# A change to a kernel

A Trainium2 kernel in raw Bass. Each change is traced through the code before it is run; then its result is given, and at the end why.

## The inputs

From the reference program:

~~~python
D_MODEL = 1024
BATCH = 1
SEQ = 1024
DEPTH = 1
MIX_WIDTH = D_MODEL
ATT_WIDTH = MIX_WIDTH // 2
SSD_WIDTH = MIX_WIDTH - ATT_WIDTH
DA_HEADS = 4
DA_HEAD_DIM = ATT_WIDTH // (2 * DA_HEADS)
DA_V_DIM = 2 * DA_HEAD_DIM
ROPE_THETA = 10000.0
Q_BLOCK = 128
SSD_HEAD_DIM = 64
SSD_HEADS = SSD_WIDTH // SSD_HEAD_DIM
SSD_GROUPS = 2
SSD_STATE = 128
SSD_CONV = 4
SSD_CHUNK = 128
PEER_HEADS = 8
PEER_NKEYS = 128
PEER_EXPERTS = PEER_NKEYS * PEER_NKEYS
PEER_TOPK = 16
PEER_DKEY = 256
PEER_TOKEN_BLOCK = 128
LN_EPS = 1e-5
RMS_EPS = 1e-5
QK_COLS = DA_HEADS * 2 * DA_HEAD_DIM
V_COLS = DA_HEADS * DA_V_DIM
SSD_BC = SSD_GROUPS * SSD_STATE
CONV_CH = SSD_WIDTH + 2 * SSD_BC
SPLIT_SIZES = [QK_COLS, QK_COLS, V_COLS, SSD_WIDTH, CONV_CH, SSD_HEADS]
IN_COLS = sum(SPLIT_SIZES)
kernel_name = 'hymba_diffattn_ssd_peer_deepnorm'
~~~

The reference program's inputs, by name, type and shape:

~~~text
x: float32 [1, 1024, 1024]
positions: int32 [1, 1024]
w_in: float32 [1, 1024, 3080]
w_out: float32 [1, 1024, 1024]
lambda_q1: float32 [1, 64]
lambda_k1: float32 [1, 64]
lambda_q2: float32 [1, 64]
lambda_k2: float32 [1, 64]
subln_g: float32 [1, 128]
conv_w: float32 [1, 4, 1024]
conv_b: float32 [1, 1024]
dt_bias: float32 [1, 8]
a_log: float32 [1, 8]
d_skip: float32 [1, 8]
ssd_norm_g: float32 [1, 512]
ln1_g: float32 [1, 1024]
ln1_b: float32 [1, 1024]
peer_wq: float32 [1, 1024, 2048]
peer_keys: float32 [1, 8, 2, 128, 128]
peer_u: float32 [1, 16384, 1024]
peer_v: float32 [1, 16384, 1024]
ln2_g: float32 [1, 1024]
ln2_b: float32 [1, 1024]
~~~

## The kernel

This version passes the check below. Parts that the changes do not touch are left out, as marked.

~~~python
import math
from contextlib import ExitStack
import numpy as np
import concourse.bass as bass
from concourse import mybir
F32 = mybir.dt.float32
U32 = mybir.dt.uint32
I32 = mybir.dt.int32
ALU = mybir.AluOpType
ACT = mybir.ActivationFunctionType
AX = mybir.AxisListType
P = 128
ATT = SSD = 512
DA_HEADS = 4
DA_DIM = 64
DA_V = 128
HALF = DA_DIM // 2
SSD_HEADS = 8
SSD_DIM = 64
CONV = 4
LAMBDA_INIT = 0.8 - 0.6 * math.exp(-0.3 * 0)
RMS_EPS = 1e-5
FAR = -1.0e30
INV_FREQ = np.float32(10000.0) ** (-np.arange(0, DA_DIM, 2, dtype=np.float32) / np.float32(DA_DIM))
TURN = 2 * math.pi
TURN_PARTS = (6.28125, 2029 * 2.0 ** -20, TURN - 6.28125 - 2029 * 2.0 ** -20)
PI_BELOW = 3.1415925
ROUND = 1.5 * 2.0 ** 23
D = 1024
T = 1024
NT = T // P
KC = D // P
HEADS = 8
NKEYS = 128
DKEY = 256
TOPK = 16
SLOTS = HEADS * TOPK
RING = 8
DIAGS = 8
LAG = 6
FIRST_HEADS = HEADS - LAG
FIRST_SLOTS = FIRST_HEADS * TOPK
U_FIRST_RING = 4
NORM_AT = 4
ALPHA = 2.0 ** 0.25
LN_EPS = 1e-5
NEG = -3.0e38
class Choice:
    def __init__(self, sb, tag):
        def buf(name, shape, dt=F32):
            return sb(name + tag, shape, dt)
        self.val = buf("val", [P, 2, TOPK])
        self.idx = buf("idx", [P, 2, TOPK], U32)
# ... lines 54 to 65 left out
def choose_experts(vec, dve, b, scores, ids, sc_done, sc_free, top_free, top_ready):
    dve.wait_ge(sc_done, 1).then_inc(sc_done, -1)
    for c in range(2):
        s = scores[:, c * NKEYS:(c + 1) * NKEYS]
        vec.max(b.val[:, c, 0:8], s)
    dve.drain()
    for c in range(2):
# ... lines 73 to 76 left out
    for c in range(2):
        vec.max(b.val[:, c, 8:16], b.work[:, c, :])
    dve.drain()
    for c in range(2):
        vec.max_index(b.idx[:, c, 8:16], b.val[:, c, 8:16], b.work[:, c, :])
    vec.tensor_tensor(b.cand[:], b.val[:, 0, :].unsqueeze(2).broadcast_to([P, TOPK, TOPK]),
                      b.val[:, 1, :].unsqueeze(1).broadcast_to([P, TOPK, TOPK]), ALU.add)
    dve.drain()
    vec.tensor_copy(b.idx_f[:], b.idx[:])
    dve.wait_ge(top_free, 1).then_inc(top_free, -1)
    flat = b.cand[:].rearrange("p a b -> p (a b)")
    rest = b.work[:].rearrange("p c n -> p (c n)")
    vec.max(b.top[:, 0:8], flat)
    dve.drain()
    vec.max_index(b.pos[:, 0:8], b.top[:, 0:8], flat)
    vec.match_replace(rest, b.top[:, 0:8], flat, NEG)
    dve.drain()
    vec.max(b.top[:, 8:16], rest)
    vec.tensor_scalar(b.neg_max[:], b.top[:, 0:1], -1.0, None, ALU.mult)
    dve.drain().then_inc(top_ready, 1)
# ... lines 97 to 103 left out
    full = [P, 2, TOPK, TOPK]
    vec.tensor_tensor(b.onehot[:], b.ab_f[:].unsqueeze(3).broadcast_to(full),
                      b.iota16[:].unsqueeze(1).unsqueeze(1).broadcast_to(full), ALU.is_equal)
    dve.drain()
    vec.tensor_tensor(b.onehot[:], b.onehot[:], b.idx_f[:].unsqueeze(2).broadcast_to(full), ALU.mult)
    dve.drain()
    vec.tensor_reduce(b.picked[:], b.onehot[:], AX.X, ALU.add)
    dve.drain()
    return vec.scalar_tensor_tensor(out=ids, in0=b.picked[:, 0, :],
                                    scalar=float(NKEYS), in1=b.picked[:, 1, :], op0=ALU.mult, op1=ALU.add)
def build_mixer(nc, x, x_t, positions, w_in, w_out, lambdas, subln_g, conv_w, conv_b, dt_bias, a_log,
                d_skip, ssd_norm_g, ln1_g, ln1_b, x1_dram, x1t_dram, peer_wq, keys_t, peer_u,
                ids_first, exp_first, coef_first, kept):
    vec, act_, mm = nc.vector, nc.scalar, nc.tensor
    with ExitStack() as ctx:
        def sb(name, shape, dt=F32, to=None):
            return (to or ctx).enter_context(nc.sbuf_tensor(name, shape, dt))
        def sem(name):
            return kept.enter_context(nc.semaphore(name))
        def handshake(name):
            return ctx.enter_context(nc.semaphore(name))
        bank = [ctx.enter_context(nc.psum_tensor(f"bank{i}", [P, 512], F32)) for i in range(4)]
        wide = [ctx.enter_context(nc.psum_tensor(f"wide{i}", [P, 1024], F32)) for i in range(2)]
# ... lines 127 to 145 left out
        xbc = sb("xbc", [P, KC, CONV - 1 + T], to=scan)
        dt_raw = sb("dt_raw", [P, NT * SSD_HEADS], to=scan)
        w_dt = sb("w_dt", [P, KC, SSD_HEADS], to=scan)
        cw = sb("cw", [P, KC, CONV], to=scan)
        cb = sb("cb", [P, KC], to=scan)
# ... lines 151 to 161 left out
        prod = sb("prod", [P, 2, ATT // 2], to=scan)
        per_head = [P, NT, SSD_HEADS]
        xs = sb("xs", [P, SSD], to=scan)
        bcs = sb("bcs", [P, 4 * P], to=scan)
        xd = sb("xd", [P, SSD], to=scan)
        xd_end = sb("xd_end", [P, SSD], to=scan)
        decay_in = sb("decay_in", [P, SSD_HEADS, P], to=scan)
        decays = sb("decays", [P, SSD_HEADS, P], to=scan)
        state = sb("state", [P, SSD], to=scan)
        ys = sb("ys", [P, SSD], to=scan)
        sq = sb("sq", [P, SSD], to=scan)
        ss = sb("ss", [P, 2], to=scan)
        rs = sb("rs", [P, 2], to=scan)
        norm_g = sb("norm_g", [P, SSD], to=scan)
        bias_dt = sb("bias_dt", [P, SSD_HEADS], to=scan)
        log_a = sb("log_a", [P, SSD_HEADS], to=scan)
        skip = sb("skip", [P, SSD_HEADS], to=scan)
        e_dt, u_dt, l_dt, dt, a, cs, ecs, dec, etot = (
            sb(n, per_head, to=scan) for n in ("e_dt", "u_dt", "l_dt", "dt", "a", "cs", "ecs", "dec", "etot"))
        chunk_in = [sem(f"chunk_in{i}") for i in range(KC)]
        w_landed = [sem(f"w_landed{i}") for i in range(2)]
        w_free = sem("w_free")
        dt_in = sem("dt_in")
        small_in = sem("small_in")
        act_group = sem("act_group")
        dve_group = sem("dve_group")
        bank_free = [sem(f"bank_free{i}") for i in range(2)]
        dt_by_heads = sem("dt_by_heads")
        dt_copied = sem("dt_copied")
        dt_done = sem("dt_done")
        xbc_ready = sem("xbc_ready")
        conv_ready = sem("conv_ready")
        conv_free = sem("conv_free")
        turns_ready = sem("turns_ready")
        trig_ready = sem("trig_ready")
        lam_ready = sem("lam_ready")
        lam_exped = sem("lam_exped")
        roped_ready = sem("roped_ready")
        roped_free = sem("roped_free")
        vecs_in = sem("vecs_in")
        prep = sem("prep")
        prep_pe = sem("prep_pe")
        exp_done = sem("exp_done")
        prep_act = sem("prep_act")
        cs_done = sem("cs_done")
        xt_done = sem("xt_done")
        xt_free = sem("xt_free")
        z_ready = sem("z_ready")
        state_for_pe = sem("state_for_pe")
        bc_done = sem("bc_done")
        bc_free = sem("bc_free")
        l_in_ready = sem("l_in_ready")
        l_in_free = sem("l_in_free")
        l_done = sem("l_done")
        l_free = sem("l_free")
# ... lines 217 to 219 left out
        decays_ready = sem("decays_ready")
        chunk_free = sem("chunk_free")
        xd_ready = sem("xd_ready")
        mixed_ready = sem("mixed_ready")
        st_done = sem("st_done")
        y_done = sem("y_done")
        y_banks_free = sem("y_banks_free")
        ss_ready = sem("ss_ready")
        rs_ready = sem("rs_ready")
        XT, BC, L, YO, ST, YD = bank[2], bank[3], bank[4], bank[5], bank[6], bank[7]
        flat = "p c h -> p (c h)"
        dt_t = decay_in[0:SSD_HEADS, :, :].rearrange("p h l -> p (h l)")
        def by_head(v):
            return v.unsqueeze(2).broadcast_to([P, SSD_HEADS, SSD_DIM])
        def heads(v):
            return v[:].rearrange("p (h d) -> p h d", d=SSD_DIM)
        blocks = [("xbc", 2048), ("xbc", 2560), ("z", 1536), ("v", 1024), ("k", 512), ("q", 0)]
        steps = 4 * NT
        def stage(step, lag):
            c, rest = divmod(step - 2 - lag, 3)
            return c if rest == 0 and 0 <= c < NT else None
        with nc.Block() as block:
            @block.sync
            def _(sp):
                def load(dst, n, c):
                    return sp.dma_start(dst, w_in[c * P:(c + 1) * P, blocks[n][1]:blocks[n][1] + 512])
# ... lines 246 to 259 left out
            def _(pool):
# ... lines 261 to 275 left out
                pool.wait_ge(step, 1).then_inc(step, -1)
                pool.wait_ge(prep, 1).then_inc(prep, -1)
                for c in range(NT):
                    pool.wait_ge(l_in_free, 1).then_inc(l_in_free, -1)
                    pool.tensor_tensor(decay_in[:], a[:, c, :].unsqueeze(2).broadcast_to([P, SSD_HEADS, P]),
                                       upper[:].unsqueeze(1).broadcast_to([P, SSD_HEADS, P]), ALU.mult).then_inc(l_in_ready, 1)
                    if c:
                        pool.wait_ge(ss_ready, 1).then_inc(ss_ready, -1)
# ... lines 284 to 287 left out
            def _(pe):
                pe.wait_ge(const_ready, 4)
                def channels(c, i):
                    return xbc[:, i, CONV - 1 + c * P:CONV - 1 + (c + 1) * P]
                def turn(n):
                    pe.wait_ge(roped_ready, 1).then_inc(roped_ready, -1)
                    pe.wait_ge(xt_free, 1).then_inc(xt_free, -1)
                    for h in range(DA_HEADS):
                        last = mm.transpose(XT[:, h * P:(h + 1) * P], roped[:, n % 2, h * P:(h + 1) * P], ident[:])
                    last.then_inc(xt_done, 1)
                def decay_half(i):
                    pe.wait_ge(l_free, 1).then_inc(l_free, -1)
                    mm.matmul(L[:], ones[:], decay_in[:, 4 * i:4 * i + 4, :].rearrange("p h l -> p (h l)"), start=True, stop=False)
                    mm.matmul(L[:], ident[:], mask_sl[:].rearrange("p h l -> p (h l)"), start=False, stop=True).then_inc(l_done, 1)
                def scan_stages(s):
                    if (c := stage(s, 3)) is not None:
                        pe.wait_ge(mixed_ready, 1).then_inc(mixed_ready, -1)
                        for h in range(SSD_HEADS):
                            last = mm.matmul(YD[:, h * SSD_DIM:(h + 1) * SSD_DIM], decays[:, h, :], xd[:, h * SSD_DIM:(h + 1) * SSD_DIM],
                                             start=True, stop=True)
                        last.then_inc(y_done, 1)
                    if (c := stage(s, 0)) is not None:
                        pe.wait_ge(xt_free, 1).then_inc(xt_free, -1)
                        for i in range(4):
                            last = mm.transpose(XT[:, i * P:(i + 1) * P], channels(c, i), ident[:])
                        last.then_inc(xt_done, 1)
                        pe.wait_ge(bc_free, 1).then_inc(bc_free, -1)
                        for g in range(2):
                            mm.transpose(BC[:, g * P:(g + 1) * P], channels(c, 4 + g), ident[:])
                        for g in range(2):
                            last = mm.matmul(BC[:, (2 + g) * P:(3 + g) * P], channels(c, 4 + g), channels(c, 6 + g), start=True, stop=True)
                        last.then_inc(bc_done, 1)
                        pe.wait_ge(l_in_ready, 1).then_inc(l_in_ready, -1)
                        decay_half(0)
                    if (c := stage(s, 1)) is not None:
                        decay_half(1)
                        pe.wait_ge(y_banks_free, 1).then_inc(y_banks_free, -1)
                        pe.wait_ge(state_for_pe, 1).then_inc(state_for_pe, -1)
                        for g in range(2):
                            mm.matmul(YO[:, g * 256:(g + 1) * 256], channels(c, 6 + g), state[:, g * 256:(g + 1) * 256], start=True, stop=True)
                    if (c := stage(s, 2)) is not None:
                        pe.wait_ge(xd_ready, 1).then_inc(xd_ready, -1)
                        pe.wait_ge(bcs_for_pe, 1).then_inc(bcs_for_pe, -1)
                        for g in range(2):
                            last = mm.matmul(ST[:, g * 256:(g + 1) * 256], bcs[:, g * P:(g + 1) * P], xd_end[:, g * 256:(g + 1) * 256],
                                             start=True, stop=True)
                        last.then_inc(st_done, 1)
                group = 0
                for n, (kind, _) in enumerate(blocks):
                    slot = n % 2
                    if n:
                        pe.wait_ge(w_landed[slot], 16).then_inc(w_landed[slot], -16)
                    for i in range(8):
                        s = group - 2 * NT
                        if n == 1 and i == 4:
                            pe.wait_ge(dt_copied, 1).then_inc(dt_copied, -1)
                            for t in range(NT):
                                last = mm.transpose(BC[:, t * SSD_HEADS:(t + 1) * SSD_HEADS], dt_t[:, t * P:(t + 1) * P],
                                                    ident[0:SSD_HEADS, 0:SSD_HEADS])
                            last.then_inc(dt_done, 1)
                        if s == 1:
                            pe.wait_ge(prep_pe, 1).then_inc(prep_pe, -1)
                            mm.matmul(YD[:, 0:64], upper[:], a[:].rearrange(flat), start=True, stop=True)
                            mm.matmul(YD[:, 64:128], ones[:], a[:].rearrange(flat), start=True, stop=True).then_inc(cs_done, 1)
                        scan_stages(s)
                        b = group % 2
                        pe.wait_ge(bank_free[b], 1).then_inc(bank_free[b], -1)
                        for c in range(KC):
                            if n == 0 and i == 0:
                                pe.wait_ge(chunk_in[c], 32)
                            if kind == "xbc":
                                lhs = w_ring[:, slot, c, (i // 2) * P:(i // 2 + 1) * P]
                                rhs = xt[:, c, (i % 2) * 512:(i % 2 + 1) * 512]
                            else:
                                lhs, rhs = xt[:, c, i * P:(i + 1) * P], w_ring[:, slot, c, :]
                            last = mm.matmul(bank[b][:], lhs, rhs, start=(c == 0), stop=(c == KC - 1))
                            if n and i == 0 and c == 0:
                                last.then_inc(w_free, 1)
                        last.then_inc(dve_group if kind in "kq" else act_group, 1)
                        group += 1
                        if kind in "kq" and (kind == "q" or i):
                            turn((kind == "q") * 8 + i - 1)
                    if n == 0:
                        pe.wait_ge(dt_in, 16).then_inc(dt_in, -16)
                        for half, out in enumerate((BC, L)):
                            for c in range(KC):
                                last = mm.matmul(out[0:SSD_HEADS, :], w_dt[:, c, :], xt[:, c, half * 512:(half + 1) * 512],
                                                 start=(c == 0), stop=(c == KC - 1))
                        last.then_inc(dt_by_heads, 1)
# ... lines 377 to 379 left out
            def _(act):
                act.dma_start(pos_i[:], positions).then_inc(small_in, 16)
                for i in range(4):
                    act.dma_start(lam_in[:, i, :], lambdas[i].partition_broadcast(P)).then_inc(small_in, 16)
                act.dma_start(cw[:], conv_w).then_inc(small_in, 16)
                act.dma_start(cb[:], conv_b).then_inc(small_in, 16)
                act.dma_start(w_dt[:], w_in[:, 3072:3072 + SSD_HEADS].rearrange("(c p) n -> p c n", p=P)).then_inc(dt_in, 16)
                for dst, src in ((bias_dt, dt_bias), (log_a, a_log), (skip, d_skip), (norm_g, ssd_norm_g)):
                    act.dma_start(dst[:], src.partition_broadcast(P)).then_inc(vecs_in, 16)
                for free in (*bank_free, xt_free, l_free):
                    act.sem_inc(free, 1)
                act.wait_ge(small_in, 16 * 7)
                act.wait_ge(vecs_in, 64)
                act.wait_ge(turns_ready, 1).then_inc(turns_ready, -1)
                act_.activation(trig[:], trig[:], ACT.Sin).then_inc(trig_ready, 1)
                act.wait_ge(lam_ready, 1).then_inc(lam_ready, -1)
                act_.activation(lam_exp[:], lam_dot[:], ACT.Exp).then_inc(lam_exped, 1)
                def smooth(ch):
                    act.wait_ge(conv_ready, 1).then_inc(conv_ready, -1)
                    act_.activation(xbc[:, ch, CONV - 1:], conv[:], ACT.Silu, bias=cb[:, ch:ch + 1])
                    act.drain().then_inc(conv_free, 1)
                def evacuate(dst, func, group):
                    act.wait_ge(act_group, 1).then_inc(act_group, -1)
                    act_.activation(dst, bank[group % 2][:], func).then_inc(bank_free[group % 2], 1)
                for ch in range(KC):
                    for half in range(2):
                        at = CONV - 1 + half * 512
                        evacuate(xbc[:, ch, at:at + 512], ACT.Copy, 2 * ch + half)
                    act.drain().then_inc(xbc_ready, 1)
                    if ch == KC // 2 - 1:
                        act.wait_ge(dt_by_heads, 1).then_inc(dt_by_heads, -1)
                        for half, src in enumerate((BC, L)):
                            act_.activation(dt_t[:, half * 512:(half + 1) * 512], src[0:SSD_HEADS, :], ACT.Copy)
                        act.drain().then_inc(dt_copied, 1)
                    if ch:
                        smooth(ch - 1)
                smooth(KC - 1)
                def keep_turned(n):
                    act.wait_ge(xt_done, 1).then_inc(xt_done, -1)
                    act.sem_inc(roped_free, 1)
                    dst = (k_t if n < NT else q_t)[:, :, (n % NT) * P:(n % NT + 1) * P]
                    act_.activation(dst, XT[:].rearrange("p (h n) -> p h n", h=DA_HEADS), ACT.Copy).then_inc(xt_free, 1)
                def dt_exponentials():
                    act.wait_ge(prep_act, 1).then_inc(prep_act, -1)
                    act_.activation(e_dt[:], e_dt[:], ACT.Exp)
                    act_.activation(log_a[:], log_a[:], ACT.Exp)
                    act.drain().then_inc(exp_done, 1)
                    act.wait_ge(prep_act, 1).then_inc(prep_act, -1)
                    act_.activation(l_dt[:], u_dt[:], ACT.Ln).then_inc(exp_done, 1)
                def decay_exponentials(c, i):
                    act.wait_ge(l_done, 1).then_inc(l_done, -1)
                    for h in range(4 * i, 4 * i + 4):
                        act_.activation(decays[:, h, :], L[:, (h % 4) * P:(h % 4 + 1) * P], ACT.Exp, bias=cs[:, c, h:h + 1])
                    act.drain().then_inc(l_free, 1)
                    act.sem_inc(decays_ready, 1)
                for s in range(steps):
                    if s == 0:
                        dt_exponentials()
                    if s == 1:
                        act.wait_ge(prep_act, 1).then_inc(prep_act, -1)
                        act_.activation(ecs[:], cs[:], ACT.Exp)
                        act_.activation(dec[:], dec[:], ACT.Exp)
                        act_.activation(etot[:], etot[:], ACT.Exp)
                        act.drain().then_inc(exp_done, 1)
                        act.wait_ge(prep_act, 1).then_inc(prep_act, -1)
                    if (c := stage(s, 0)) is not None:
                        act.wait_ge(xt_done, 1).then_inc(xt_done, -1)
                        act.wait_ge(chunk_free, 1).then_inc(chunk_free, -1)
                        act_.activation(xs[:], XT[:], ACT.Copy)
                        act.drain().then_inc(xt_free, 1)
                        act.sem_inc(xs_ready, 1)
                        act.wait_ge(bc_done, 1).then_inc(bc_done, -1)
                        act_.activation(bcs[:], BC[:], ACT.Copy)
                        act.drain().then_inc(bc_free, 1)
                        act.sem_inc(bcs_for_pe, 1)
                        decay_exponentials(c, 0)
                    if (c := stage(s, 1)) is not None:
                        decay_exponentials(c, 1)
                        act.sem_inc(l_in_free, 1)
                    if s < NT:
                        evacuate(z[:, s, :], ACT.Silu, s)
# ... lines 461 to 468 left out
            def _(dve):
# ... lines 470 to 479 left out
                full = [P, NT, HALF]
                vec.tensor_tensor(ang[:], pos_f[:].unsqueeze(2).broadcast_to(full), freq[:].unsqueeze(1).broadcast_to(full), ALU.mult)
                dve.drain()
                for i, quarter in enumerate((0.25, 0.0)):
                    t, n = trig[:, i], whole[:]
                    vec.tensor_scalar(n, ang[:], 1 / TURN, quarter, ALU.mult, ALU.add)
                    dve.drain()
                    vec.tensor_scalar(n, n, ROUND, None, ALU.add)
                    dve.drain()
                    vec.tensor_scalar(n, n, ROUND, None, ALU.subtract)
                    dve.drain()
                    vec.tensor_copy(t, ang[:])
                    for part in TURN_PARTS:
                        dve.drain()
                        vec.scalar_tensor_tensor(out=t, in0=n, scalar=-part, in1=t, op0=ALU.mult, op1=ALU.add)
                    dve.drain()
                    vec.tensor_scalar(t, t, quarter * TURN, PI_BELOW, ALU.add, ALU.min)
                    dve.drain()
                    vec.tensor_scalar(t, t, -PI_BELOW, None, ALU.max)
                dve.drain().then_inc(turns_ready, 1)
                dve.wait_ge(lam_exped, 1).then_inc(lam_exped, -1)
                vec.tensor_tensor(lam[:], lam_exp[:, 0:1], lam_exp[:, 1:2], ALU.subtract)
                dve.drain()
                vec.tensor_scalar(minus_lam[:], lam[:], LAMBDA_INIT, -1.0, ALU.add, ALU.mult)
                for ch in range(KC):
                    dve.wait_ge(xbc_ready, 1).then_inc(xbc_ready, -1)
                    dve.wait_ge(conv_free, 1).then_inc(conv_free, -1)
                    vec.tensor_scalar(conv[:], xbc[:, ch, 0:T], cw[:, ch, 0:1], None, ALU.mult)
                    for i in range(1, CONV):
                        dve.drain()
                        vec.scalar_tensor_tensor(out=conv[:], in0=xbc[:, ch, i:i + T], scalar=cw[:, ch, i:i + 1],
                                                 in1=conv[:], op0=ALU.mult, op1=ALU.add)
                    dve.drain().then_inc(conv_ready, 1)
                dve.wait_ge(dt_done, 1).then_inc(dt_done, -1)
                vec.tensor_copy(dt_raw[:], BC[:, 0:NT * SSD_HEADS])
                dve.drain().then_inc(bc_free, 1)
                dve.wait_ge(trig_ready, 1).then_inc(trig_ready, -1)
                dve.sem_inc(roped_free, 2)
                vec.memset(state[:], 0.0).then_inc(state_for_pe, 1)
                dve.sem_inc(l_in_free, 1)
                dve.sem_inc(chunk_free, 1)
                dve.sem_inc(y_banks_free, 1)
                dve.wait_ge(vecs_in, 64)
                raw = dt_raw[:].rearrange("p (c h) -> p c h", h=SSD_HEADS)
                vec.tensor_tensor(raw, raw, bias_dt[:].unsqueeze(1).broadcast_to(per_head), ALU.add)
                dve.drain()
                vec.tensor_scalar(u_dt[:], raw, -1.0, None, ALU.mult)
                dve.drain()
                vec.tensor_tensor(e_dt[:], raw, u_dt[:], ALU.min)
                dve.drain().then_inc(prep_act, 1)
                dve.wait_ge(exp_done, 1).then_inc(exp_done, -1)
                vec.tensor_scalar(u_dt[:], e_dt[:], 1.0, None, ALU.add)
                dve.drain().then_inc(prep_act, 1)
                vec.tensor_scalar(dt[:], u_dt[:], -1.0, None, ALU.add)
                dve.drain()
                vec.tensor_tensor(e_dt[:], e_dt[:], dt[:], ALU.subtract)
                dve.wait_ge(exp_done, 1).then_inc(exp_done, -1)
                vec.reciprocal(u_dt[:], u_dt[:])
                dve.drain()
                vec.tensor_tensor(e_dt[:], e_dt[:], u_dt[:], ALU.mult)
                vec.tensor_scalar(dt[:], raw, 0.0, None, ALU.max)
                dve.drain()
                vec.tensor_tensor(dt[:], dt[:], e_dt[:], ALU.add)
                dve.drain()
                vec.tensor_tensor(dt[:], dt[:], l_dt[:], ALU.add)
                vec.tensor_scalar(log_a[:], log_a[:], -1.0, None, ALU.mult)
                dve.drain()
                vec.tensor_tensor(a[:], dt[:], log_a[:].unsqueeze(1).broadcast_to(per_head), ALU.mult)
                dve.drain().then_inc(prep, 1)
                dve.sem_inc(prep_pe, 1)
                dve.wait_ge(cs_done, 1).then_inc(cs_done, -1)
                both = YD[:, 0:128].rearrange("p (k c h) -> p k c h", k=2, h=SSD_HEADS)
                vec.tensor_copy(cs[:], both[:, 0])
                vec.tensor_copy(etot[:], both[:, 1])
                dve.drain()
                vec.tensor_tensor(dec[:], etot[:], cs[:], ALU.subtract)
                dve.drain().then_inc(prep_act, 1)
                dve.wait_ge(exp_done, 1).then_inc(exp_done, -1)
                vec.tensor_scalar(cs[:], cs[:], -1.0, None, ALU.mult)
                dve.drain().then_inc(prep_act, 1)
                def rope(n):
                    t, b = n % NT, n % 2
                    dve.wait_ge(dve_group, 1).then_inc(dve_group, -1)
                    src = bank[b][:].rearrange("p (g two n) -> p g two n", two=2, n=HALF)
                    dst = roped[:, n % 2, :].rearrange("p (g two n) -> p g two n", two=2, n=HALF)
                    part = [P, 2 * DA_HEADS, HALF]
                    cos = trig[:, 0, t, :].unsqueeze(1).broadcast_to(part)
                    sin = trig[:, 1, t, :].unsqueeze(1).broadcast_to(part)
                    p0, p1 = (prod[:, i, :].rearrange("p (g n) -> p g n", n=HALF) for i in range(2))
                    dve.wait_ge(roped_free, 1).then_inc(roped_free, -1)
                    vec.tensor_tensor(p0, src[:, :, 1, :], sin, ALU.mult)
                    vec.tensor_tensor(p1, src[:, :, 0, :], sin, ALU.mult)
                    vec.tensor_tensor(dst[:, :, 0, :], src[:, :, 0, :], cos, ALU.mult)
                    vec.tensor_tensor(dst[:, :, 1, :], src[:, :, 1, :], cos, ALU.mult)
                    dve.drain().then_inc(bank_free[b], 1)
                    vec.tensor_tensor(dst[:, :, 0, :], dst[:, :, 0, :], p0, ALU.subtract)
                    vec.tensor_tensor(dst[:, :, 1, :], dst[:, :, 1, :], p1, ALU.add)
                    dve.drain().then_inc(roped_ready, 1)
                for s in range(steps):
                    if (c := stage(s, 3)) is not None:
# ... lines 580 to 583 left out
                        vec.tensor_tensor(ys[:], ys[:], YD[:], ALU.add)
                        dve.drain().then_inc(y_banks_free, 1)
                        dve.sem_inc(chunk_free, 1)
                        vec.tensor_tensor(ys[:], ys[:], sq[:], ALU.add)
                        dve.drain()
# ... lines 589 to 597 left out
                    if (c := stage(s, 0)) is not None:
                        dve.wait_ge(xs_ready, 1).then_inc(xs_ready, -1)
                        vec.tensor_tensor(heads(xd), heads(xs), by_head(dt[:, c, :]), ALU.mult)
                        dve.drain()
                        vec.tensor_tensor(heads(xd_end), heads(xd), by_head(dec[:, c, :]), ALU.mult)
                        dve.drain().then_inc(xd_ready, 1)
                    for g in range(2):
                        if (c := stage(s, 1 + g)) is not None:
                            dve.wait_ge(decays_ready, 1).then_inc(decays_ready, -1)
                            vec.tensor_tensor(decays[:, 4 * g:4 * g + 4, :], decays[:, 4 * g:4 * g + 4, :],
                                              bcs[:, (2 + g) * P:(3 + g) * P].unsqueeze(1).broadcast_to([P, 4, P]), ALU.mult)
                            if g:
                                dve.drain().then_inc(mixed_ready, 1)
                    if (c := stage(s, 2)) is not None:
                        dve.wait_ge(st_done, 1).then_inc(st_done, -1)
                        vec.tensor_tensor(heads(state), heads(state), by_head(etot[:, c, :]), ALU.mult)
                        dve.drain()
                        vec.tensor_tensor(state[:], state[:], ST[:], ALU.add)
                        dve.drain().then_inc(state_for_pe, 1)
                    if (c := stage(s, 4)) is not None:
                        dve.wait_ge(rs_ready, 1).then_inc(rs_ready, -1)
# ... lines 619 to 706 left out
        SC, TP, PV, OP = wide, bank[0:2], bank[2], bank[3]
        items = NT * DA_HEADS
        CHOICE = 15
        last_step = items - 1 + 12
        def choice(n, lag):
            g, rest = divmod(n - CHOICE - lag, DA_HEADS)
            return g if rest == 0 and 0 <= g < HEADS // 2 else None
        def products(n):
            def count(k):
                if k < CHOICE + 7:
                    return 0
                return (2, 2, 3, 4)[k % DA_HEADS]
            done = sum(count(k) for k in range(n))
            return range(min(done, FIRST_SLOTS), min(done + count(n), FIRST_SLOTS))
        def tail(n, lag):
            t, rest = divmod(n - lag, DA_HEADS)
            return t if rest == 0 and 0 <= t < NT else None
        with nc.Block() as block:
            @block.sync
# ... lines 726 to 728 left out
                def load_pair(g):
                    part = slice(g * 2 * DKEY, (g + 1) * 2 * DKEY)
                    sp.dma_start(wq_pair[:], peer_wq[:, part].rearrange("(c p) n -> p c n", p=P)).then_inc(wq_in, 16)
                    sp.dma_start(keys_pair[:], keys_t[:, part]).then_inc(wq_in, 16)
# ... lines 733 to 780 left out
            def _(pe):
                def scores(n):
                    t, h = divmod(n, DA_HEADS)
                    keys = (t + 1) * P
                    for c in range(2):
                        rows = slice(c * DA_DIM, (c + 1) * DA_DIM)
                        pe.wait_ge(sc_free[c], 1).then_inc(sc_free[c], -1)
                        for k0 in range(0, keys, 512):
                            k1 = min(keys, k0 + 512)
                            diagonal = k1 == keys
                            last = mm.matmul(SC[c][:, k0:k1], q_t[rows, h, t * P:(t + 1) * P], k_t[rows, h, k0:k1],
# ... lines 792 to 795 left out
                def turn(n):
                    t = n // DA_HEADS
                    pe.wait_ge(w_ready, 1).then_inc(w_ready, -1)
                    for h2 in range(t // 4 + 1):
                        pe.wait_ge(t_free[h2], 1).then_inc(t_free[h2], -1)
                        for k in range(4 * h2, min(4 * h2 + 4, t + 1)):
                            last = mm.transpose(TP[h2][:, (k % 4) * P:(k % 4 + 1) * P], probs0[:, n % 3, k * P:(k + 1) * P], ident[:])
                        last.then_inc(t_done[h2], 1)
                def weigh(n):
                    t, h = divmod(n, DA_HEADS)
                    if h == 0:
                        pe.wait_ge(pv_free, 1).then_inc(pv_free, -1)
                    pe.wait_ge(wt_ready, 1).then_inc(wt_ready, -1)
                    for k in range(t + 1):
                        last = mm.matmul(PV[:, h * P:(h + 1) * P], wt[:, n % 2, k, :], val[:, k, h * P:(h + 1) * P],
                                         start=(k == 0), stop=(k == t))
                    if h == DA_HEADS - 1:
                        last.then_inc(pv_done, 1)
                for n in range(last_step + 1):
# ... lines 815 to 846 left out
                    if (t := tail(n, 10)) is not None:
                        if t == 0:
                            pe.wait_ge(w_out_in, 32)
                        pe.wait_ge(mix_ready, 1).then_inc(mix_ready, -1)
                        for half in range(2):
                            if half == 0 and choice(n, 3) is not None:
                                pe.wait_ge(pair_for_pe, 1).then_inc(pair_for_pe, -1)
                            else:
                                pe.wait_ge(op_free, 1).then_inc(op_free, -1)
                            for c in range(KC):
                                last = mm.matmul(OP[:], mix_t[:, c, :], w_ring[:, half, c, :],
                                                 start=(c == 0), stop=(c == KC - 1))
                            last.then_inc(op_done, 1)
# ... lines 860 to 868 left out
            def _(act):
# ... lines 870 to 873 left out
                for n in range(last_step + 1):
                    if n < items:
                        keys = (n // DA_HEADS + 1) * P
                        for c in range(2):
                            act.wait_ge(mx_ready[c], 1).then_inc(mx_ready[c], -1)
                            act_.activation((probs0[:, n % 3] if c == 0 else probs1[:, n % 2])[:, 0:keys], SC[c][:, 0:keys], ACT.Exp, bias=mx[:, n % 2, c:c + 1],
                                            scale=DA_DIM ** -0.5, accum_out=rsum[:, n % 3, c:c + 1])
                            act.drain().then_inc(sc_free[c], 1)
                        act.sem_inc(probs_ready, 1)
                    for which in range(2):
                        if (g := choice(n, 6 + which)) is not None:
                            act.wait_ge(top_ready, 1).then_inc(top_ready, -1)
                            act_.activation(exp_first[:, (2 * g + which) * TOPK:(2 * g + which + 1) * TOPK], b.top[:], ACT.Exp,
                                            bias=b.neg_max[:, 0:1]).then_inc(top_free, 1)
                    if 2 <= n < items + 2:
                        m = n - 2
                        t = m // DA_HEADS
                        for h2 in range(t // 4 + 1):
                            k0, k1 = 4 * h2, min(4 * h2 + 4, t + 1)
                            act.wait_ge(t_done[h2], 1).then_inc(t_done[h2], -1)
                            act_.activation(wt[:, m % 2, k0:k1, :].rearrange("p k n -> p (k n)"), TP[h2][:, 0:(k1 - k0) * P], ACT.Copy)
                            act.drain().then_inc(t_free[h2], 1)
                        act.sem_inc(wt_ready, 1)
                    if tail(n, 6) is not None:
                        act.wait_ge(pv_done, 1).then_inc(pv_done, -1)
                        for h in range(DA_HEADS):
                            part = slice(h * DA_V, (h + 1) * DA_V)
                            act_.activation(att[:, part], PV[:, part], ACT.Copy, scale=rinv[:, tail(n, 6) % 2, h, 0:1])
                        act.drain().then_inc(pv_free, 1)
                        act.sem_inc(att_copied, 1)
# ... lines 904 to 921 left out
                    if choice(n, 0) is not None:
                        act.wait_ge(q_done, 1).then_inc(q_done, -1)
                        act_.activation(q_pair[:], OP[:], ACT.Copy).then_inc(q_copied, 1)
                    if choice(n, 1) is not None:
                        act.wait_ge(qt_done, 1).then_inc(qt_done, -1)
                        act_.activation(qt_pair[:], OP[:], ACT.Copy).then_inc(qt_copied, 1)
                    if choice(n, 2) is not None:
                        act.wait_ge(pair_scored, 1).then_inc(pair_scored, -1)
# ... lines 930 to 934 left out
                act.wait_ge(dots_ready, 1).then_inc(dots_ready, -1)
                act_.activation(dots_first[:], dots_first[:], ACT.Gelu).then_inc(gelu_ready, 1)
            @block.vector
            def _(dve):
# ... lines 939 to 1040 left out
def refine_rsqrt(nc, dve, out, var, std, tmp):
    vec = nc.vector
    vec.reciprocal(out, std)
    dve.drain()
    vec.tensor_tensor(tmp, out, out, ALU.mult)
    dve.drain()
    vec.tensor_tensor(tmp, tmp, var, ALU.mult)
    dve.drain()
    vec.tensor_scalar(tmp, tmp, -0.5, 1.5, ALU.mult, ALU.add)
    dve.drain()
    vec.tensor_tensor(out, out, tmp, ALU.mult)
    dve.drain()
def build_experts(nc, x1_dram, x1t_dram, ids_first, exp_first, coef_first, peer_wq, keys_t, peer_u, peer_v, ln2_g, ln2_b, out):
    with ExitStack() as ctx:
        def sb(name, shape, dt=F32):
            return ctx.enter_context(nc.sbuf_tensor(name, shape, dt))
        def ps(name, shape):
            return ctx.enter_context(nc.psum_tensor(name, shape, F32))
        def sem(name):
            return ctx.enter_context(nc.semaphore(name))
# ... lines 1061 to 1134 left out
        def rounds(eng, body):
            body(1, True, True, False)
            with eng.Fori(2, NT) as r:
                body(r, True, True, True)
            body(NT, False, True, True)
            body(NT + 1, False, False, True)
        def groups(r, eng, group, turn):
            for g in range(LAG):
                group(g, g % 2, True)
            turn()
            with eng.Fori(LAG // 2, HEADS // 2) as half:
                for par in range(2):
                    group(half * 2 + par, par, not (isinstance(r, int) and r == NT))
# ... lines 1148 to 1150 left out
            def round_(r, sel, v, ended):
                if sel:
                    sp.wait_ge(sel_free, 1).then_inc(sel_free, -1)
                    sp.dma_start(x1t_sel[:].rearrange("p c n -> p (c n)"),
                                 x1t_dram[bass.ds(r * P, P), :]).then_inc(sel_in, 16)
                if ended:
                    sp.wait_ge(y_ready, 1).then_inc(y_ready, -1)
                    sp.dma_start(out[bass.ds((r - 2) * P, P), :], y[:]).then_inc(y_free, 16)
                if sel:
                    sp.wait_ge(xu_free, 1).then_inc(xu_free, -1)
                    sp.dma_start(x1_u[:], x1_dram[bass.ds(r * P, P), :]).then_inc(xu_in, 16)
# ... lines 1162 to 1188 left out
            def gather(ring, slot, table, ids, par, j, landed):
                pool.indirect_dma_start(ring[:, slot, :], None, table,
                                        bass.IndirectOffsetOnAxis(ap=ids[:, par, j:j + 1], axis=0))\
                    .then_inc(landed[slot], 16)
# ... lines 1193 to 1230 left out
                def turn():
                    pass
                def group(g, par, u):
                    def add_rows(j0, j1):
                        for j in range(j0, j1):
                            slot = j % RING
                            pe.wait_ge(diag_ready, 1).then_inc(diag_ready, -1)
                            pe.wait_ge(v_landed[slot], (((r - 1) * HEADS + g) * (TOPK // RING) + j // RING + 1) * 16)
                            nc.tensor.matmul(acc[0][:], diag[:, j % DIAGS, :], v_ring[:, slot, 0:512],
                                             start=False, stop=False, skip_group_check=True)\
                                .then_inc(diag_free, 1)
                            nc.tensor.matmul(acc[1][:], diag[:, j % DIAGS, :], v_ring[:, slot, 512:1024],
                                             start=False, stop=False, skip_group_check=True)\
                                .then_inc(v_free, 1)
# ... lines 1245 to 1284 left out
                    def diagonals(j0, j1):
                        for j in range(j0, j1):
                            act.wait_ge(diag_free, 1).then_inc(diag_free, -1)
                            nc.scalar.activation(diag[:, j % DIAGS, :], ident[:], ACT.Copy,
                                                 scale=coef_v[:, par, j:j + 1]).then_inc(diag_ready, 1)
# ... lines 1290 to 1378 left out
                def turn():
                    dve.wait_ge(opened, 1).then_inc(opened, -1)
                    if sel:
                        dve.sem_inc(xu_free, 1)
                        dve.wait_ge(xu_in, 16).then_inc(xu_in, -16)
                        dve.sem_inc(xu_for_pe, 1)
# ... lines 1385 to 1389 left out
_INS = ['x', 'x_t', 'positions', 'w_in', 'w_out', 'lambda_q1', 'lambda_k1', 'lambda_q2', 'lambda_k2', 'subln_g', 'conv_w',
        'conv_b', 'dt_bias', 'a_log', 'd_skip', 'ssd_norm_g', 'ln1_g', 'ln1_b', 'peer_wq', 'peer_keys', 'peer_u', 'peer_v',
        'ln2_g', 'ln2_b']
def build(nc, x, x_t, positions, w_in, w_out, lambda_q1, lambda_k1, lambda_q2, lambda_k2, subln_g, conv_w, conv_b, dt_bias,
          a_log, d_skip, ssd_norm_g, ln1_g, ln1_b, peer_wq, peer_keys, peer_u, peer_v, ln2_g, ln2_b, out):
    x1_dram = nc.dram_tensor("x1_rows", (T, D), F32).ap()
    x1t_dram = nc.dram_tensor("x1_tiles_t", (T, D), F32).ap()
    with ExitStack() as kept:
        ids_first = kept.enter_context(nc.sbuf_tensor("ids_first", [P, SLOTS], U32))
        exp_first = kept.enter_context(nc.sbuf_tensor("exp_first", [P, SLOTS], F32))
        coef_first = kept.enter_context(nc.sbuf_tensor("coef_first", [P, FIRST_SLOTS], F32))
        build_mixer(nc, x, x_t, positions, w_in, w_out, (lambda_q1, lambda_k1, lambda_q2, lambda_k2), subln_g, conv_w, conv_b,
                    dt_bias, a_log, d_skip, ssd_norm_g, ln1_g, ln1_b, x1_dram, x1t_dram, peer_wq, peer_keys, peer_u,
                    ids_first, exp_first, coef_first, kept)
        build_experts(nc, x1_dram, x1t_dram, ids_first, exp_first, coef_first, peer_wq, peer_keys, peer_u, peer_v, ln2_g, ln2_b, out)
def kernel(**inputs):
# ... lines 1406 to 1415 left out
    for name in _INS:
        arrays[f"in_{name}_dram"] = np.ascontiguousarray(a[name])
        args.append(nc.dram_tensor(f"in_{name}_dram", a[name].shape, mybir.dt.from_np(a[name].dtype), kind="ExternalInput").ap())
    args.append(nc.dram_tensor("out_0_dram", (T, D), F32, kind="ExternalOutput").ap())
# ... lines 1420 to 1423 left out
~~~

## The check

Each version is built for the chip and then run in the instruction-level simulator with its race detector on. The run must end, and the outputs must be finite and agree with the reference within bounds. A version can fail by a data race, a semaphore race, a deadlock, NaN or inf, wrong values, a read of memory that it has not written, or a refusal by the build. The simulator fills memory that was never written with NaN and refuses most reads of bytes that still belong to an earlier tile.

## Change 1, to the kernel above

~~~diff
--- before.py
+++ after.py
@@ -401,8 +401,17 @@
                 def evacuate(dst, func, group):
                     act.wait_ge(act_group, 1).then_inc(act_group, -1)
                     act_.activation(dst, bank[group % 2][:], func).then_inc(bank_free[group % 2], 1)
+                def dt_exponentials():
+                    act.wait_ge(prep_act, 1).then_inc(prep_act, -1)
+                    act_.activation(e_dt[:], e_dt[:], ACT.Exp)
+                    act_.activation(log_a[:], log_a[:], ACT.Exp)
+                    act.drain().then_inc(exp_done, 1)
+                    act.wait_ge(prep_act, 1).then_inc(prep_act, -1)
+                    act_.activation(l_dt[:], u_dt[:], ACT.Ln).then_inc(exp_done, 1)
                 for ch in range(KC):
                     for half in range(2):
+                        if ch == KC - 1 and half:
+                            dt_exponentials()
                         at = CONV - 1 + half * 512
                         evacuate(xbc[:, ch, at:at + 512], ACT.Copy, 2 * ch + half)
                     act.drain().then_inc(xbc_ready, 1)
@@ -419,13 +428,6 @@
                     act.sem_inc(roped_free, 1)
                     dst = (k_t if n < NT else q_t)[:, :, (n % NT) * P:(n % NT + 1) * P]
                     act_.activation(dst, XT[:].rearrange("p (h n) -> p h n", h=DA_HEADS), ACT.Copy).then_inc(xt_free, 1)
-                def dt_exponentials():
-                    act.wait_ge(prep_act, 1).then_inc(prep_act, -1)
-                    act_.activation(e_dt[:], e_dt[:], ACT.Exp)
-                    act_.activation(log_a[:], log_a[:], ACT.Exp)
-                    act.drain().then_inc(exp_done, 1)
-                    act.wait_ge(prep_act, 1).then_inc(prep_act, -1)
-                    act_.activation(l_dt[:], u_dt[:], ACT.Ln).then_inc(exp_done, 1)
                 def decay_exponentials(c, i):
                     act.wait_ge(l_done, 1).then_inc(l_done, -1)
                     for h in range(4 * i, 4 * i + 4):
@@ -433,8 +435,6 @@
                     act.drain().then_inc(l_free, 1)
                     act.sem_inc(decays_ready, 1)
                 for s in range(steps):
-                    if s == 0:
-                        dt_exponentials()
                     if s == 1:
                         act.wait_ge(prep_act, 1).then_inc(prep_act, -1)
                         act_.activation(ecs[:], cs[:], ACT.Exp)
@@ -501,7 +501,47 @@
                 vec.tensor_tensor(lam[:], lam_exp[:, 0:1], lam_exp[:, 1:2], ALU.subtract)
                 dve.drain()
                 vec.tensor_scalar(minus_lam[:], lam[:], LAMBDA_INIT, -1.0, ALU.add, ALU.mult)
+                def prepare_steps():
+                    dve.wait_ge(dt_done, 1).then_inc(dt_done, -1)
+                    vec.tensor_copy(dt_raw[:], BC[:, 0:NT * SSD_HEADS])
+                    dve.drain().then_inc(bc_free, 1)
+                    dve.wait_ge(trig_ready, 1).then_inc(trig_ready, -1)
+                    dve.sem_inc(roped_free, 2)
+                    vec.memset(state[:], 0.0).then_inc(state_for_pe, 1)
+                    dve.sem_inc(l_in_free, 1)
+                    dve.sem_inc(chunk_free, 1)
+                    dve.sem_inc(y_banks_free, 1)
+                    dve.wait_ge(vecs_in, 64)
+                    raw = dt_raw[:].rearrange("p (c h) -> p c h", h=SSD_HEADS)
+                    vec.tensor_tensor(raw, raw, bias_dt[:].unsqueeze(1).broadcast_to(per_head), ALU.add)
+                    dve.drain()
+                    vec.tensor_scalar(u_dt[:], raw, -1.0, None, ALU.mult)
+                    dve.drain()
+                    vec.tensor_tensor(e_dt[:], raw, u_dt[:], ALU.min)
+                    dve.drain().then_inc(prep_act, 1)
+                    dve.wait_ge(exp_done, 1).then_inc(exp_done, -1)
+                    vec.tensor_scalar(u_dt[:], e_dt[:], 1.0, None, ALU.add)
+                    dve.drain().then_inc(prep_act, 1)
+                    vec.tensor_scalar(dt[:], u_dt[:], -1.0, None, ALU.add)
+                    dve.drain()
+                    vec.tensor_tensor(e_dt[:], e_dt[:], dt[:], ALU.subtract)
+                    dve.wait_ge(exp_done, 1).then_inc(exp_done, -1)
+                    vec.reciprocal(u_dt[:], u_dt[:])
+                    dve.drain()
+                    vec.tensor_tensor(e_dt[:], e_dt[:], u_dt[:], ALU.mult)
+                    vec.tensor_scalar(dt[:], raw, 0.0, None, ALU.max)
+                    dve.drain()
+                    vec.tensor_tensor(dt[:], dt[:], e_dt[:], ALU.add)
+                    dve.drain()
+                    vec.tensor_tensor(dt[:], dt[:], l_dt[:], ALU.add)
+                    vec.tensor_scalar(log_a[:], log_a[:], -1.0, None, ALU.mult)
+                    dve.drain()
+                    vec.tensor_tensor(a[:], dt[:], log_a[:].unsqueeze(1).broadcast_to(per_head), ALU.mult)
+                    dve.drain().then_inc(prep, 1)
+                    dve.sem_inc(prep_pe, 1)
                 for ch in range(KC):
+                    if ch == KC - 1:
+                        prepare_steps()
                     dve.wait_ge(xbc_ready, 1).then_inc(xbc_ready, -1)
                     dve.wait_ge(conv_free, 1).then_inc(conv_free, -1)
                     vec.tensor_scalar(conv[:], xbc[:, ch, 0:T], cw[:, ch, 0:1], None, ALU.mult)
@@ -510,43 +550,6 @@
                         vec.scalar_tensor_tensor(out=conv[:], in0=xbc[:, ch, i:i + T], scalar=cw[:, ch, i:i + 1],
                                                  in1=conv[:], op0=ALU.mult, op1=ALU.add)
                     dve.drain().then_inc(conv_ready, 1)
-                dve.wait_ge(dt_done, 1).then_inc(dt_done, -1)
-                vec.tensor_copy(dt_raw[:], BC[:, 0:NT * SSD_HEADS])
-                dve.drain().then_inc(bc_free, 1)
-                dve.wait_ge(trig_ready, 1).then_inc(trig_ready, -1)
-                dve.sem_inc(roped_free, 2)
-                vec.memset(state[:], 0.0).then_inc(state_for_pe, 1)
-                dve.sem_inc(l_in_free, 1)
-                dve.sem_inc(chunk_free, 1)
-                dve.sem_inc(y_banks_free, 1)
-                dve.wait_ge(vecs_in, 64)
-                raw = dt_raw[:].rearrange("p (c h) -> p c h", h=SSD_HEADS)
-                vec.tensor_tensor(raw, raw, bias_dt[:].unsqueeze(1).broadcast_to(per_head), ALU.add)
-                dve.drain()
-                vec.tensor_scalar(u_dt[:], raw, -1.0, None, ALU.mult)
-                dve.drain()
-                vec.tensor_tensor(e_dt[:], raw, u_dt[:], ALU.min)
-                dve.drain().then_inc(prep_act, 1)
-                dve.wait_ge(exp_done, 1).then_inc(exp_done, -1)
-                vec.tensor_scalar(u_dt[:], e_dt[:], 1.0, None, ALU.add)
-                dve.drain().then_inc(prep_act, 1)
-                vec.tensor_scalar(dt[:], u_dt[:], -1.0, None, ALU.add)
-                dve.drain()
-                vec.tensor_tensor(e_dt[:], e_dt[:], dt[:], ALU.subtract)
-                dve.wait_ge(exp_done, 1).then_inc(exp_done, -1)
-                vec.reciprocal(u_dt[:], u_dt[:])
-                dve.drain()
-                vec.tensor_tensor(e_dt[:], e_dt[:], u_dt[:], ALU.mult)
-                vec.tensor_scalar(dt[:], raw, 0.0, None, ALU.max)
-                dve.drain()
-                vec.tensor_tensor(dt[:], dt[:], e_dt[:], ALU.add)
-                dve.drain()
-                vec.tensor_tensor(dt[:], dt[:], l_dt[:], ALU.add)
-                vec.tensor_scalar(log_a[:], log_a[:], -1.0, None, ALU.mult)
-                dve.drain()
-                vec.tensor_tensor(a[:], dt[:], log_a[:].unsqueeze(1).broadcast_to(per_head), ALU.mult)
-                dve.drain().then_inc(prep, 1)
-                dve.sem_inc(prep_pe, 1)
                 dve.wait_ge(cs_done, 1).then_inc(cs_done, -1)
                 both = YD[:, 0:128].rearrange("p (k c h) -> p k c h", k=2, h=SSD_HEADS)
                 vec.tensor_copy(cs[:], both[:, 0])
~~~

### Trace

1. The hunks, in order.
   - ACT, first hunk: `dt_exponentials` is defined earlier and called in the evacuation loop at `ch == KC - 1 and half`, before group 15's `evacuate`. It touches `e_dt`, `log_a`, `u_dt`, `l_dt`, `prep_act`, `exp_done`.
   - ACT, second hunk: the old definition goes.
   - ACT, third hunk: the `s == 0` call goes.
   - DVE, fourth hunk: `prepare_steps` is defined from the old straight-line block and called at `ch == KC - 1`, before the convolution of channel block 7. It touches BC, `dt_raw`, `state`, the dt buffers, `bias_dt`, `log_a`, `a`, and semaphores `dt_done`, `bc_free`, `trig_ready`, `roped_free`, `state_for_pe`, `l_in_free`, `chunk_free`, `y_banks_free`, `vecs_in`, `prep_act`, `exp_done`, `prep`, `prep_pe`.
   - DVE, fifth hunk: the old block after the loop goes. No shape, index or allocation changes.

2. Does the new ACT/DVE order close a wait cycle? ACT at `ch=6` evacuates groups 12 and 13, raises `xbc_ready` for block 6, then runs `smooth(5)`. That needs `conv_ready` of block 5, which DVE gives before reaching block 6. At `ch=7` ACT evacuates group 14 into half 0, then stops at `act.wait_ge(prep_act, 1)`.
   DVE at `ch=6` needs `xbc_ready` 6 (given) and `conv_free` from `smooth(5)` (given). It finishes conv 6, raises `conv_ready`, and enters `prepare_steps`. Nothing there needs group 15 or `smooth(6)`.

3. Is `dt_done` reachable by then? PE raises it at `n == 1 and i == 4`, before group 12, after `dt_copied`. ACT raises `dt_copied` at `ch == 3`, after groups 6 and 7, and its `dt_by_heads` wait is met by PE after group 7. Between, PE runs groups 8 to 11, whose banks ACT frees by evacuating 6 to 9: 6 and 7 before the dt copy, 8 and 9 at `ch=4`. ACT at `ch=4` also runs `smooth(3)`, which needs only conv 3. Groups 12 and 13, which conv 6 needs, lie behind `dt_done` on PE's queue, so the count is there when DVE asks.

4. The exchange itself. DVE waits `trig_ready` (raised by ACT's Sin near its start) and `vecs_in` 64, then raises `prep_act` to 1. ACT takes it, does both Exps, drains, raises `exp_done`. DVE takes it, rewrites `u_dt`, drains, raises `prep_act`. ACT takes it, runs Ln, and raises `exp_done` on that instruction. DVE takes that before `vec.reciprocal(u_dt[:], u_dt[:])`. Each semaphore alternates 0, 1, 0, with each consumer finished before the next raise, so no increment can stand in for another. ACT then evacuates group 15, raises `xbc_ready` 7 and runs `smooth(6)`, whose `conv_ready` was raised in step 2. DVE returns, finds `xbc_ready` 7 and `conv_free` from `smooth(6)`, and does conv 7. ACT's `smooth(KC - 1)` follows. No cycle appears.

5. Does PE stall inside the exchange in a way that matters? Group 15 goes to bank 1, freed by group 13. Group 16 goes to bank 0, freed by group 14, which ACT evacuates before the new call. At group 17 (s=1) PE waits `prep_pe`, raised at the end of `prepare_steps`. It then writes YD and raises `cs_done`; its group 17 needs bank 1, freed when ACT evacuates group 15. None of these is awaited by the exchange, so the chain runs forward only.

6. After conv 7, DVE waits `cs_done`, copies YD, forms `dec`, and raises `prep_act` a third time. ACT's next `prep_act` wait is at `s == 1`, after `evacuate(z[:, 0, :], ..., 0)`. PE's group 16 supplies that evacuation. The fourth `prep_act` follows `exp_done` from the drain at `s == 1`, in the same alternation. The count of pairs is unchanged: four raises, four takes.

7. Memory, BC. PE writes the transposes, `last.then_inc(dt_done, 1)`; DVE copies BC and drains before `bc_free`. PE's next BC write is at stage 0 of s=2 behind `pe.wait_ge(bc_free, 1)`. No other engine touches BC between: ACT's read of `BC[0:SSD_HEADS]` drained before `dt_copied`. The bank has one accessor at a time.

8. Memory, `decay_in`. `prep` and `l_in_free` now rise sooner, so Pool's product into `decay_in` can run while conv 7 is under way. Could it overwrite `dt_t`, which is a view of the same bytes? The readers of `dt_t` are the PE transposes, complete at `dt_done`, which DVE took before `prep`; Pool waits on `prep`. ACT's writes of `dt_t` are earlier still, behind `dt_copied`. Pool reads `a`, written and drained before `prep`. PE reads `decay_in` at s=2 behind `l_in_ready`. Closed. The `step` wait before `prep` has its source left out, but that source is not altered by any printed line.

9. Other early increments. `roped_free` by 2: the only writer of `roped` is DVE's own `rope`, later in its queue. `chunk_free`: ACT's `xs` write waits also for `xt_done` at s=2, and `xd` work follows. `y_banks_free` and `state_for_pe`: PE's first use is stage 1, s=3, and the memset carries its own increment. YD at s=1 precedes any stage 3 use. An early credit on these permits nothing that was still in use.

10. Same-engine pipelining. The Trainium skill says a Vector read after write needs more than program order. `prepare_steps` begins after conv 6's `dve.drain()`; inside, each dependent pair keeps its drain or cross-engine wait. One pair has a wait and a drain: `e_dt` minus `dt` is followed by the `exp_done` wait, the reciprocal, then a drain, before `e_dt` is read. It ends at a drain before conv 7. Conv 7's first write to `conv` is behind `conv_free`, raised by ACT's drain. On ACT, `log_a` and `e_dt` are drained; `xbc` blocks are disjoint from the dt buffers.

11. Does the move lose data that conv 7 or the scan needs? `u_dt`, `e_dt`, `dt`, `a` and `state` are separate `sb` allocations on `scan`; conv 7 reads `xbc`, `cw` and its own buffer. Where `conv` is allocated is left out. The SBUF bytes newly written during conv 7 are Pool's in `decay_in`, and `dt_t` already held live data there during earlier convolutions (from `ch == 3` on ACT), so nothing printed points to an overlap.

12. Names. `dt_exponentials` is now defined before its first call. `raw` becomes local to `prepare_steps`; its printed uses are all inside. Lines 580 to 583, 589 to 597 and 619 to 706 are left out, so a later use cannot be excluded, but none is printed. The helper assigns no other outer name, so `dt`, `a` and `state` resolve by closure. Exp and Ln now sit between Copy and Silu; the Trainium skill says the back end places a table load before every activation that needs one, so values stand.

13. Forecast: the arithmetic is the same and the exchange is placed at matching points on both queues. The riskiest access is Pool's earlier write of `decay_in` over `dt_t`, closed by `dve.wait_ge(dt_done, 1)` ahead of `dve.drain().then_inc(prep, 1)`. The riskiest wait is ACT's `prep_act` before group 15, closed because DVE needs only group 14's predecessors. A pass is expected.

Verdict before the run: it passes the check (chance of passing: 91 in 100).

### Result

The version failed with a data race.

~~~text
RaceCondition: Single-core race (core 0)
READ(xbc) without proper synchronization with prior op WRITE(xbc) which is Activation instruction #42, but this READ is only synchronized with Activation instructions through #41.
Prior Instruction I-1073 : ACT Activation out=[dt.float32@xbc_set+6165:[[8216, 128], [1, 1024]]] in=[dt.float32@conv_set:[[1024, 128], [1, 1024]], dt.float32@cb_set+6:[[8, 128], [1, 1]], 1, 0] func=ActivationFunctionType.Silu 
Current Instruction I-346 :  PE Matmult out=[dt.float32@bank3_set+256:[[512, 128], [1, 128]]] in=[dt.float32@xbc_set+6165:[[8216, 128], [1, 128]], dt.float32@xbc_set+4111:[[8216, 128], [1, 128]]] start_tensor_calc=True stop_tensor_calc=True tile_size=(128, 128) tile_position=(0, 0) 
~~~

## Trying a fix

PE matmul I-346 reads `xbc` at 6165 = 6*1027+3 and 4111 = 4*1027+3: channel blocks 6 and 4 for `BC` at `s == 2`. ACT's I-1073, #42, is `smooth(6)`, writing block 6. PE is ordered only through #41: its last `bank_free` wait, at group 17, counts group 15's evacuation, before that Silu. Formerly `exp_done` followed `smooth(KC - 1)` and reached PE through `prep_pe`; calling `dt_exponentials()` before group 15 cut this chain. Block 7 is equally exposed. PE needs an ordering after `smooth(KC - 1)`. The first `bc_free` credit is taken directly before these reads, so ACT should raise it there. DVE's `BC` copy remains ordered through `prep_act`; delaying `prep_pe` until after block 7's convolution alone would not cover its Silu.

~~~diff
--- before.py
+++ after.py
@@ -424,4 +424,5 @@
                         smooth(ch - 1)
                 smooth(KC - 1)
+                act.sem_inc(bc_free, 1)
                 def keep_turned(n):
                     act.wait_ge(xt_done, 1).then_inc(xt_done, -1)
@@ -505,5 +506,5 @@
                     dve.wait_ge(dt_done, 1).then_inc(dt_done, -1)
                     vec.tensor_copy(dt_raw[:], BC[:, 0:NT * SSD_HEADS])
-                    dve.drain().then_inc(bc_free, 1)
+                    dve.drain()
                     dve.wait_ge(trig_ready, 1).then_inc(trig_ready, -1)
                     dve.sem_inc(roped_free, 2)
~~~

The first `bc_free` credit now follows the drain of the last Silu, so PE's reads of blocks 6 and 7 are ordered. Its count stays one. ACT's last Silu needs only DVE's final convolution and groups through 15, not PE's `s == 2` stage, so no wait cycle appears. DVE's copy of `BC` still precedes the credit through `prep_act`. The remaining risk is an ordering lost in left-out lines; a pass is likely. Chance of passing: 88 in 100.

The patched version passed the check.

The pass confirms that raising the first `bc_free` credit after `smooth(KC - 1)` removes the reported race and exposes no second one in this check; the patched version was not run on a chip. The patch cures the fault and keeps both moved blocks. It gives up the earlier `bc_free` credit, so the transposes of blocks 4 and 5 into `BC` wait for the last Silu too.

## Why change 1 failed

Engines synchronise only through semaphores, as the Trainium skill states, so a read on PE needs a chain of waits that starts after the write on ACT. Before the change, the first `exp_done` after `smooth(KC - 1)` began that chain. Block 6 had a second chain, from `smooth(6)` through `conv_free` and conv 7 to DVE's `bc_free` and `prep_pe`; moving the DVE block ahead of conv 7 cut that one too. PE's other waits were no substitute: `xt_free` was an initial credit, and `l_in_ready` stands after the matmul. A chip could read unsmoothed values too (not run).

The trace in hindsight. Step 9's "An early credit on these permits nothing that was still in use" holds for the four credits it names, but the step left out the early `prep_pe`. The trace checked buffers guarded by name and never asked what the late position of `dt_exponentials` had ordered as a side effect. Step 7 followed the earlier `bc_free` only to the BC bank, not to the `xbc` operands of the matmul that writes it; the patched version moves that very credit. Step 8 followed the earlier `prep` only into `decay_in`. Step 11 looked at `xbc` only as conv 7's input, and step 10 dismissed it as "disjoint from the dt buffers"; no step visited PE's `channels(c, 6 + g)` reads. Step 13's forecast of a pass was false.

The printed code showed it: `smooth` raises only `conv_free`, which DVE consumes, so PE has no direct wait on the Silu output. Step 4 even placed `smooth(6)` after the exchange, and step 5 noted that `prep_pe` comes at the end of `prepare_steps`. Following those two to s = 2 gives the unordered read. The deadlock reasoning in steps 2 to 6 agrees with the run reaching the race report.

To carry over. When a handshake is moved earlier on a queue, list the reads and writes that it used to follow there and now precedes, and for each one find a chain of waits that still orders the conflicting accesses on other engines.
